# A change to a kernel

A Trainium2 kernel in raw Bass. Each change is traced through the code before it is run; then its result is given, and at the end why.

## The inputs

From the reference program:

~~~python
D_MODEL = 1024
BATCH = 1
SEQ = 256
DEPTH = 1
MIX_WIDTH = 256
CONV_K = 3
GMLP_GROUPS = 4
GMLP_CHUNK = 128
HEAD_DIM = 64
SB_HEADS = MIX_WIDTH // HEAD_DIM
FOX_HEADS = MIX_WIDTH // HEAD_DIM
Q_BLOCK = 128
N_BRANCH = 4
FFN_HIDDEN = -(-8 * D_MODEL // (3 * 256)) * 256
EPS = 1e-6
IN_SPLIT_SIZES = (MIX_WIDTH, MIX_WIDTH, MIX_WIDTH, 2 * MIX_WIDTH, MIX_WIDTH, MIX_WIDTH, MIX_WIDTH,
                  MIX_WIDTH, MIX_WIDTH, MIX_WIDTH, FOX_HEADS, N_BRANCH * D_MODEL)
N_IN = sum(IN_SPLIT_SIZES)
GRID_W = 64
CTX_LEN = 256
N_HEADS = 8
HEAD_DIM_2 = D_MODEL // 16
QK_W = N_HEADS * 2 * HEAD_DIM_2
V_W = N_HEADS * 2 * HEAD_DIM_2
ATTN_SCALE = HEAD_DIM_2 ** -0.5
ROT_FREQS = HEAD_DIM_2 // 4
ROPE_BASE = 10000.0
LAMBDA_STD = 0.1
F_GROUPS = 4
F_GROUP_DIM = D_MODEL // 8
F_W = F_GROUPS * F_GROUP_DIM
Q_OFF = 0
K_OFF = Q_OFF + QK_W
V_OFF = K_OFF + QK_W
F_OFF = V_OFF + V_W
GA_OFF = F_OFF + F_W
GF_OFF = GA_OFF + D_MODEL
PROJ_W = GF_OFF + D_MODEL
N_GROUPS = 4
def setup_inputs(seed=0):
    out = dict(first_inputs(seed))
    for name, value in second_inputs(seed + 1).items():
        if name != "x":
            out[name + "_2"] = value
    return out
def setup_inputs(seed=0):
    import zlib
    import numpy as np
    out = dict(_drawn_inputs(seed))
    spreads = {}
    factors = {'gmlp_ln_g': 5.027,
     'gmlp_ln_b': 8.0,
     'fox_q_norm_g': 7.164,
     'fox_k_norm_g': 6.886,
     'b_mod_2': 3.91,
     'norm1_g_2': 8.0,
     'norm2_g_2': 7.775,
     'lam_q1_2': 64.0,
     'lam_k1_2': 64.0,
     'lam_q2_2': 6.037,
     'lam_k2_2': 5.57,
     'subln_g_2': 8.0,
     'b_router_group_2': 8.0,
     'b_router_expert_2': 8.0,
     'final_g_2': 8.15}
    for name, (base, spread) in spreads.items():
        noise = np.random.default_rng([zlib.crc32(name.encode()), seed]).standard_normal(out[name].shape)
        drawn = base * np.exp(spread * noise) if base else spread * noise
        out[name] = __import__('jax').numpy.asarray(drawn.astype(out[name].dtype))
    for name, factor in factors.items():
        out[name] = (out[name] * factor).astype(out[name].dtype)
    return out
~~~

## The kernel

This version passes the check below. Parts that the changes do not touch are left out, as marked.

~~~python
from contextlib import ExitStack
import numpy as np
import concourse.bass as bass
from concourse import mybir
F32 = mybir.dt.float32
F32R = mybir.dt.float32r
ALU = mybir.AluOpType
ACT = mybir.ActivationFunctionType
AX = mybir.AxisListType
P = 128
D = 1024
SEQ = 256
KT = D // P
TT = SEQ // P
# ... lines 15 to 17 left out
FFN_GROUPS = -(-FFN // 512)
HEADS1 = 4
# ... lines 20 to 25 stand in the diff
COL = 512
SLOT = 4 * COL
RING = 4
# ... lines 29 to 34 left out
def shape_tables():
    i = np.arange(P)
    parts = {}
# ... lines 38 to 41 left out
    strict = (i[:, None] < i[None, :]) * 1.0
# ... lines 43 to 61 left out
    parts["dft_tok"] = dft.reshape(TT, P, 2 * SEQ).transpose(1, 0, 2).reshape(P, -1)
    w = 2 * np.pi * np.outer(i, i) / P
# ... lines 64 to 75 stand in the diff
    ROWS[_name] = (sum(n for _, n in ROWS.values()), _n)
N_ROWS = sum(n for _, n in ROWS.values())
def plan_chunks(a):
    def cols(w, start, n=COL):
        return w[:, start:start + n].rearrange("(k p) n -> p k n", p=P)
# ... lines 81 to 107 left out
    gate, up, down = (a[f"w_exp_{n}_2"][0] for n in ("gate", "up", "down"))
# ... lines 109 to 115 left out
def plan_units(chunks):
    pieces, units, of_chunk = [], [], []
    for c, (name, src) in enumerate(chunks):
        _, ks, n = src.shape
        split = not name.startswith("mod")
        per_piece = 4 if n <= COL else 2
        per_unit = per_piece // 2 if split else per_piece
        maker = None if not split else "dve" if name in ("ffn_g", "ffn_u", "ffn_o", "eg", "eu", "ed") else "pool"
        of_chunk.append([])
        for k0 in range(0, ks, per_piece):
            kn = min(per_piece, ks - k0)
            pieces.append(dict(chunk=c, k0=k0, ks=kn, n=n, units=[]))
# ... lines 128 to 134 stand in the diff
            unit["split"] = counts["split"]
            unit["lo"] = counts[unit["maker"]]
# ... lines 137 to 142 left out
def block_pair_kernel(nc, a, out):
    chunks = plan_chunks(a)
    pieces, units, units_of = plan_units(chunks)
    index = {}
# ... lines 147 to 150 left out
    with ctx:
        def sb(name, shape, dt=F32):
            return ctx.enter_context(nc.sbuf_tensor(name, shape, dt))
        sems = {}
        def sem(name):
            if name not in sems:
# ... lines 157 to 163 stand in the diff
        acts = sb("acts", [P, 10240], F32R)
        arena = sb("arena", [P, 19456])
# ... lines 166 to 169 left out
        bs = sb("bs", [P, 2, P])
        bf = sb("bf", [P, HEADS1])
# ... lines 172 to 177 stand in the diff
        PM = ctx.enter_context(nc.psum_tensor("mix_ps", [P, 4, 512], F32))
        def at(start, *dims):
            n = int(np.prod(dims))
            v = arena[:, start:start + n]
            if len(dims) == 1:
                return v
            names = "abcd"[:len(dims)]
            return v.rearrange(f"p ({' '.join(names)}) -> p {' '.join(names)}", **dict(zip(names, dims)))
        def tab(name, *dims):
            s, n = TABLE_AT[name]
            v = tables[:, s:s + n]
            if not dims:
                return v
            names = "abcd"[:len(dims)]
            return v.rearrange(f"p ({' '.join(names)}) -> p {' '.join(names)}", **dict(zip(names, dims)))
# ... lines 193 to 198 left out
        ident = tab("ident")
        ones = tab("ones")
# ... lines 201 to 203 left out
        SQ, SK, SV = at(8712, 2, SEQ), at(9224, 2, SEQ), at(9736, TT, MIX)
# ... lines 205 to 209 left out
        WS, WST = at(16408, 4, P), at(17432, 4, P)
# ... lines 211 to 220 left out
        QT = at(0, KT, SEQ)
        KTT = at(2048, KT, 2 * SEQ)
# ... lines 223 to 225 left out
        FN = at(14336, TT, COL)
        DT = at(15360, 2, 512)
        PP = at(16384, 2, 2, 512)
        RAW = at(16384, 2, 2, SEQ)
        ROT = at(17408, 2, 2, SEQ)
        AA = at(18432, 2, 512)
        CTX = at(14336, TT, D)
        XN2, JUNK2 = at(16384, TT, D), at(18432, D)
        SB = at(0, KT, P)
        G1 = at(1024, D)
        Y = at(2048, TT, D)
        XN3 = at(4096, TT, D)
        G2 = at(6144, D)
        JUNK3 = at(0, D)
        TF2 = at(8192, KT, SEQ)
        ACC = at(2048, TT, D)
# ... lines 242 to 252 stand in the diff
        fs = st[:, 64:160]
        ds = st[:, 160:208]
        ms = st[:, 208:416]
# ... lines 256 to 269 left out
        lo_made = {"dve": sem("lo_by_vector"), "pool": sem("lo_by_gpsimd")}
        def landed_wait(eng, i):
            eng.wait_ge(landed[i % RING], 16 * (i // RING + 1))
        def after(u, n=3):
# ... lines 274 to 282 left out
        def make_lo(eng, u):
            unit = units[u]
            eng.wait_ge(hi_made, unit["split"] + 1)
            eng.tensor_tensor(part(w_lo, u), raw_unit(u), part(w_hi, u), ALU.subtract).then_inc(lo_made[unit["maker"]], 1)
        step = {}
# ... lines 288 to 294 stand in the diff
            return step["ffn"] + (c if c < 2 else 5 + 3 * (c - 2) if c < 7 else 19)
# ... lines 296 to 299 left out
        made = [sem("pair0_made"), sem("pair1_made")]
        freed = [sem("pair0_freed"), sem("pair1_freed")]
        def pair_wait(eng, p, bank):
            eng.wait_ge(made[p % 2], 2 * (p // 2) + 1 + bank)
        def pair_free_wait(eng, p):
            if p >= 2:
                eng.wait_ge(freed[p % 2], 2 * (p // 2))
        def bank(p, b):
            return PG[:, 2 * (p % 2) + b, :]
        TURN = {"x1": 0, "merged": 1, "x2": 2, "ctx": 3, "x3": 4, "heads": 5, "y2": 6, "x4": 7}
        rows_ready, turned = sem("rows_ready"), sem("turned")
# ... lines 311 to 316 stand in the diff
                return made[p % 2], 2 * (p // 2) + 2
            name = chunks[i][0]
            c = index[name].index(i)
# ... lines 320 to 328 stand in the diff
            unit = units[u]
            if "used" in unit:
                return sem("unit_used"), unit["used"] + 1
            if chunks[unit["chunk"]][0] == "branch":
# ... lines 333 to 349 stand in the diff
            sp.wait_ge(sem("out_sent"), 16 * TT)
        @block.gpsimd
        def _(pool):
            def load(dst, src, name, n=16):
                pool.dma_start(dst, src).then_inc(sem(name), n)
# ... lines 355 to 390 left out
            def lo_up_to(u):
                while at_unit[0] <= u:
                    if units[at_unit[0]]["maker"] == "pool":
                        make_lo(pool, at_unit[0])
                    at_unit[0] += 1
# ... lines 396 to 412 left out
            load(BM[0:1, 0, :], a["b_mod_2"][:, 2 * D:3 * D], "late_in")
            load(BM[0:1, 1, :], a["b_mod_2"][:, 5 * D:6 * D], "late_in")
# ... lines 415 to 424 stand in the diff
            mm = nc.tensor.matmul
# ... lines 426 to 437 left out
            def product(c, outs, first=True, final=True):
                for u in units_of[c]:
                    product_unit(u, outs, first, final)
# ... lines 441 to 473 left out
            pe.wait_ge(sem("tables_in"), 16)
# ... lines 475 to 604 left out
            def whole(c):
                held = sorted({units[u]["piece"] for u in units_of[c]})
                for q in held:
                    landed_wait(pe, q)
                return lambda k: raw(held[k // 4])[:, k % 4, :]
# ... lines 610 to 622 left out
            def up(chunk, p, r):
                pair_free_wait(pe, p)
                product(chunk, four_cols(p, r, tiles=chunks[chunk][1].shape[2] // P))
            def down(r, e):
                return lambda t: tokens(None, t, src=hidden_at(r)[:, e % 2])
# ... lines 628 to 710 left out
            for n in range(N + 2):
                if n < N:
                    c, q = n // 4, n % 4
                    p = step["g2"] + c
                    if q == 0:
                        pair_free_wait(pe, p)
                    product_unit(units_of[index["g2"][c]][q], rows(p, lambda t: tokens(1, t)), True, True)
                    scores(n)
                if 1 <= n <= N:
# ... lines 720 to 736 stand in the diff
            pair_free_wait(pe, p + 1)
            product(index["fo"][0], [(bank(p + half, t), "rows", tokens(None, t, src=four), slice(half * COL, (half + 1) * COL), True,
                                      (made[(p + half) % 2], 1)) for half in range(2) for t in range(TT)])
            cols_ready("heads")
            for half in range(2):
                pair_free_wait(pe, step["y"] + 2 + half)
                product(index["ao"][half], rows(step["y"] + 2 + half, lambda t: tokens(0, t)))
            turn("y2", Y)
            cols_ready("y2")
# ... lines 746 to 770 stand in the diff
            chain = [0]
            def link(ins):
                chain[0] += 1
                ins.then_inc(sem("act_chain"), 1)
                act.wait_ge(sem("act_chain"), chain[0])
            at_unit = [0]
            def hi_up_to(u):
                while at_unit[0] <= min(u, len(units) - 1):
                    if units[at_unit[0]]["maker"]:
                        make_hi(act, at_unit[0])
                    at_unit[0] += 1
            def hi_for(name, c=-1):
                hi_up_to(after(units_of[index[name][c]][-1]))
# ... lines 784 to 786 left out
            def norm_squares(name, src, junk):
                j = NORM[name]
                for t in range(TT):
                    A(junk, src[:, t, :], ACT.Square, accum_out=ss[:, 2 * j + t:2 * j + t + 1]).then_inc(squares, 1)
                    act.wait_ge(squares, 2 * j + t + 1)
            def cols(name, r, full, scale=None, shift=None):
                j = TURN[name]
                for k in range(4, KT):
                    if k % 2 == 0:
                        act.wait_ge(turned, 4 * j + k // 2 + 1)
                    src = PM[:, k // 2, (k % 2) * SEQ:(k % 2 + 1) * SEQ]
# ... lines 798 to 801 left out
                    if shift is not None:
# ... lines 803 to 811 stand in the diff
            act.wait_ge(sem("consts_read"), 2)
            A(silu_c[:, :, 0], feats("c_2", 0, 8), ACT.Silu)
            A(silu_c[:, :, 1], feats("c_ctx_2", 0, 8), ACT.Silu).then_inc(sem("silu_c"), 1)
# ... lines 815 to 975 left out
            for c in range(2):
# ... lines 977 to 980 left out
                act.nop().then_inc(freed[p % 2], 2)
            cols("heads", 0, TF2)
# ... lines 983 to 1012 stand in the diff
        def _(dve):
            V_ = nc.vector
            chain = [0]
            def link(ins):
                chain[0] += 1
                ins.then_inc(sem("vec_chain"), 1)
                dve.wait_ge(sem("vec_chain"), chain[0])
# ... lines 1020 to 1036 left out
            def lo_up_to(u):
                while at_unit[0] <= min(u, len(units) - 1):
                    if units[at_unit[0]]["maker"] == "dve":
                        make_lo(dve, at_unit[0])
                    at_unit[0] += 1
            def lo_for(name, c=-1):
                lo_up_to(after(units_of[index[name][c]][-1]))
# ... lines 1044 to 1046 left out
            def cols(name, r, full, scale=None, shift=None):
                j = TURN[name]
                for k in range(4):
                    if k % 2 == 0:
                        dve.wait_ge(turned, 4 * j + k // 2 + 1)
                    src = PM[:, k // 2, (k % 2) * SEQ:(k % 2 + 1) * SEQ]
                    if scale is None:
                        ins = V_.tensor_copy(full[:, k, :], src)
                    elif shift is None:
# ... lines 1056 to 1061 stand in the diff
                dve.wait_ge(cols_act, j + 1)
                V_.tensor_tensor(place[:, r, 1, 4:KT, :], full[:, 4:KT, :], place[:, r, 0, 4:KT, :], ALU.subtract).then_inc(cols_dve, 1)
# ... lines 1064 to 1079 left out
            dve.wait_ge(sem("tables_in"), 16)
# ... lines 1081 to 1143 left out
            V_.tensor_tensor(T3, T3, tab("strict").unsqueeze(1).to_broadcast([P, 4, 384]), ALU.mult).then_inc(sem("stick_l"), 1)
# ... lines 1145 to 1208 left out
            for half in range(2):
                p = step["out1"] + half
                for t in range(TT):
# ... lines 1212 to 1215 left out
                    V_.nop().then_inc(freed[p % 2], 1)
            lo_for("out1")
            norm_rows("x2", x, XN, True)
# ... lines 1219 to 1224 stand in the diff
                    V_.tensor_tensor(buf[:, 2 * b:2 * b + 2, :], buf[:, 2 * b:2 * b + 2, :],
                                     bank(p, b).rearrange("p (j q) -> p j q", j=2), ALU.mult).then_inc(freed[p % 2], 1 if tiles == 4 else 2)
                dve.wait_ge(freed[p % 2], 2 * (p // 2 + 1))
                split(dst[:, 0, 0:tiles, :], dst[:, 1, 0:tiles, :], buf[:, 0:tiles, :], done)
# ... lines 1229 to 1328 left out
            for half in range(2):
                p = step["out2"] + half
                for t in range(TT):
# ... lines 1332 to 1334 left out
                    V_.tensor_tensor(tmp, G1[:, half * COL:(half + 1) * COL], bank(p, t), ALU.mult).then_inc(freed[p % 2], 1)
                    dve.wait_ge(freed[p % 2], 2 * (p // 2) + t + 1)
# ... lines 1337 to 1343 stand in the diff
                             ALU.add).then_inc(sem("logits_read"), 1)
            dve.wait_ge(sem("logits_read"), 1)
            lg, le = L[:, :, 0:4], L[:, :, 4:20]
            rev = tab("rev").unsqueeze(1).to_broadcast([P, TT, 4])
# ... lines 1348 to 1351 left out
            def first_max(src, top, hot, tmp):
                link(V_.tensor_reduce(top, src, AX.X, ALU.max))
                link(V_.tensor_tensor(hot, src, spread(top), ALU.is_equal))
                link(V_.tensor_tensor(hot, hot, rev, ALU.mult))
                link(V_.tensor_reduce(tmp, hot, AX.X, ALU.max))
# ... lines 1357 to 1363 stand in the diff
                                      ghot[:, t, :].unsqueeze(2).to_broadcast([P, 4, 4]), ALU.mult))
# ... lines 1365 to 1386 left out
            gates = ms[:, 176:208].rearrange("p (t g e) -> p t g e", t=TT, g=4)
# ... lines 1388 to 1421 stand in the diff
        "fox_k_norm_g", "fox_forget_b", "w_branch", "w_out", "norm_ffn_g", "w_ffn_in", "w_ffn_out", "c_2", "ctx_2",
# ... lines 1423 to 1438 left out
~~~

## The check

Each version is built for the chip and then run in the instruction-level simulator with its race detector on. The run must end, and the outputs must be finite and agree with the reference within bounds. A version can fail by a data race, a semaphore race, a deadlock, NaN or inf, wrong values, a read of memory that it has not written, or a refusal by the build. The simulator fills memory that was never written with NaN and refuses most reads of bytes that still belong to an earlier tile. The race detector takes semaphore waits and drains, with what follows from them, as order. Queue order serves between TensorE's matmuls and transposes, except in the row-tile case below; on another engine it does not order a compute instruction's write after an earlier compute instruction's read, whatever the distance. It also counts as data races, when nothing orders them, two engines on one PSUM bank and 32-partition quadrant, reads included; two matmuls from different row tiles of one tiling mode into one bank and quadrant; and two Pool instructions in which different Q7 cores both read or both write the same 16 partitions, the cores being counted from each operand's start partition. A wait on an engine's compute instruction covers its earlier compute instructions. Most reads of SBUF or PSUM bytes last written under another tensor's name are refused, padding included.

## Change 1, to the kernel above

~~~diff
--- before.py
+++ after.py
@@ -20,6 +20,9 @@
 HD = 64
 HEADS2 = 8
 NEXP = 16
+PER_GROUP = 4
+GROUPS = NEXP // PER_GROUP
+WINDOWS = GROUPS + 1
 HID = 512
 EPS = 1e-6
 NEG = -1e30
@@ -64,12 +67,14 @@
     parts["dft_cos"] = np.cos(w) / np.sqrt(P)
     parts["dft_nsin"] = -np.sin(w) / np.sqrt(P)
     parts["rev"] = np.tile(np.array([4.0, 3.0, 2.0, 1.0]), (P, 1))
+    parts["slots"] = np.tile(np.arange(WINDOWS * P), (P, 1))
     at, start = {}, 0
     for name, a in parts.items():
         at[name] = (start, a.shape[1])
         start += a.shape[1]
     return np.concatenate(list(parts.values()), 1).astype(np.float32), at
 TABLES, TABLE_AT = shape_tables()
+RESIDENT = TABLE_AT["slots"][0]
 ROWS = {}
 for _name, _n in (("norm_mix_g", 8), ("norm_ffn_g", 8), ("norm1_g_2", 8), ("norm2_g_2", 8), ("c_2", 8),
                   ("c_ctx_2", 8), ("b_mod_2", 48), ("w_conv", 6)):
@@ -128,7 +133,8 @@
             for k in range(k0, k0 + kn, per_unit):
                 pieces[-1]["units"].append(len(units))
                 of_chunk[c].append(len(units))
-                units.append(dict(piece=len(pieces) - 1, chunk=c, k0=k, ks=min(per_unit, k0 + kn - k), n=n, maker=maker))
+                maker_of = "pool" if name in ("eg", "eu", "ed") and len(of_chunk[c]) == 2 else maker
+                units.append(dict(piece=len(pieces) - 1, chunk=c, k0=k, ks=min(per_unit, k0 + kn - k), n=n, maker=maker_of))
     counts = dict(split=0, dve=0, pool=0, used=0)
     for u, unit in enumerate(units):
         if unit["maker"]:
@@ -157,7 +163,7 @@
                 sems[name] = ctx.enter_context(nc.semaphore(name))
             return sems[name]
         ring = sb("ring", [P, RING * SLOT])
-        tables = sb("tables_sb", [P, TABLES.shape[1]])
+        tables = sb("tables_sb", [P, RESIDENT])
         x = sb("x_sb", [P, TT, D])
         w_hi = sb("w_hi", [P, UNITS * UNIT], F32R)
         w_lo = sb("w_lo", [P, UNITS * UNIT], F32R)
@@ -172,6 +178,7 @@
         rb = sb("rb", [P, 20])
         modT = sb("modT", [P, 4, KT, 2])
         silu_c = sb("silu_c", [P, KT, 2])
+        crowded = sb("crowded", [1, 1], mybir.dt.int32)
         half_root = sb("half_root", [P, 16])
         st = sb("st", [P, 416])
         PG = ctx.enter_context(nc.psum_tensor("gemm_ps", [P, 4, 512], F32))
@@ -242,11 +249,25 @@
         BM = at(16384, 2, D)
         FINAL = at(18432, D)
         wr = at(7168, KT, 20)
-        SL = at(10240, 2, 4, SEQ)
+        JUNK4 = at(10240, D)
+        IOTA = at(7328, WINDOWS * P)
+        ACCG = at(8192, 2, D)
+        SL = at(10240, 2, COL)
+        HROW = at(11264, 2, COL)
+        PICK = at(12288, TT, WINDOWS * P)
+        PICK_T = at(13568, WINDOWS, SEQ)
+        XF = at(14848, KT, P)
+        SLOT_GATES = at(15872, WINDOWS, NEXP)
+        rank = at(15952, TT, 4)
+        place_of = at(15960, 8)
+        XO = at(0, KT, P)
+        HO = at(1024, 4, P)
         place = acts[:, 0:8192].rearrange("p (r h k q) -> p r h k q", r=2, h=2, k=KT)
         four = acts[:, 8192:10240].rearrange("p (h k q) -> p h k q", h=2, k=4)
         def hidden_at(r):
             return acts[:, 4096 * r:4096 * (r + 1)].rearrange("p (b h k q) -> p b h k q", b=2, h=2, k=4)
+        win_T = acts[:, 0:4096].rearrange("p (b h k q) -> p b h k q", b=2, h=2, k=KT)
+        hs = acts[:, 4096:6144].rearrange("p (b h k q) -> p b h k q", b=2, h=2, k=4)
         ss = st[:, 0:16]
         rs = st[:, 16:32]
         gm = st[:, 32:64]
@@ -288,7 +309,7 @@
         n_steps = 0
         for name, n in (("in", 6), ("gate", 8), ("branch", 8), ("out1", 2), ("ffn", 20),
                         ("q", 2), ("k", 4), ("v", 4), ("f", 1), ("g2", 4), ("mod_g1", 2),
-                        ("y", 4), ("out2", 2), ("mod_g2", 2), ("exp", 2 * NEXP)):
+                        ("y", 4), ("out2", 2), ("mod_g2", 2), ("exp", NEXP)):
             step[name] = n_steps
             n_steps += n
         def mod_step(c):
@@ -311,6 +332,23 @@
         cols_dve, cols_act = sem("cols_by_vector"), sem("cols_by_scalar")
         NORM = {"x1": 0, "x2": 1, "ctx": 2, "x3": 3, "x4": 4, "last": 5}
         squares = sem("squares")
+        SIDE = {}
+        for g in range(GROUPS):
+            e = PER_GROUP * g
+            if g >= 1:
+                SIDE[e, "down"] = ("scatter", g - 1, 0)
+                SIDE[e + 1, "up"] = ("scatter", g - 1, 1)
+                SIDE[e + 1, "down"] = ("scatter", g - 1, 2)
+                SIDE[e + 2, "up"] = ("scatter", g - 1, 3)
+            if g + 1 < GROUPS:
+                SIDE[e + 1, "gate"] = ("gather", g + 1, 0)
+                SIDE[e + 2, "down"] = ("gather", g + 1, 1)
+        side_order = [("gather", 0, 0), ("gather", 0, 1)]
+        side_order += [SIDE[e, at_] for e in range(NEXP) for at_ in ("up", "gate", "down") if (e, at_) in SIDE]
+        side_at = {job: j for j, job in enumerate(side_order)}
+        side_made, side_read = sem("side_made"), sem("side_read")
+        def gathers_before(g, half):
+            return 2 * g + half
         block = ctx.enter_context(nc.Block())
         def last_product(i):
             def of_step(p):
@@ -320,9 +358,12 @@
             if name == "ffn_o":
                 return sem("ffn_made"), c + 1
             if name == "ed":
-                return sem("expert_made"), 4 * (c + 1)
+                return sem("expert_made"), 2 * (c + 1)
+            if name in ("eg", "eu"):
+                p = step["exp"] + c
+                return made[p % 2], 2 * (p // 2) + (1 if name == "eg" else 2)
             steps = {"branch": step["branch"] + 4 * c + 3, "k": step["k"] + 2 * c + 1, "v": step["v"] + 2 * c + 1,
-                     "fo": step["y"] + 1, "ao": step["y"] + 2 + c, "eg": step["exp"] + 2 * c, "eu": step["exp"] + 2 * c + 1}
+                     "fo": step["y"] + 1, "ao": step["y"] + 2 + c}
             of = {"ffn_g": gate_step, "ffn_u": up_step, "mod_T": mod_step}
             return of_step(of[name](c) if name in of else steps[name] if name in steps else step[name] + c)
         def unit_done(u):
@@ -333,17 +374,32 @@
                 p = step["branch"] + 4 * index["branch"].index(unit["chunk"]) + unit["k0"] // 2
                 return made[p % 2], 2 * (p // 2) + 2
             return last_product(unit["chunk"])
+        def whole_chunk(half, k=KT):
+            v = ring[:, half * KT * COL:(half + 1) * KT * COL]
+            return v.rearrange("p (k n) -> p k n", k=k)
         @block.sync
         def _(sp):
             for i, q in enumerate(pieces):
                 if i >= RING:
-                    u = pieces[i - RING]["units"][-1]
-                    if units[u]["maker"]:
-                        sp.wait_ge(lo_made[units[u]["maker"]], units[u]["lo"] + 1)
-                    else:
-                        sp.wait_ge(*last_product(units[u]["chunk"]))
+                    for u in pieces[i - RING]["units"]:
+                        if units[u]["maker"]:
+                            sp.wait_ge(lo_made[units[u]["maker"]], units[u]["lo"] + 1)
+                        else:
+                            sp.wait_ge(*last_product(units[u]["chunk"]))
                 src = chunks[q["chunk"]][1][:, q["k0"]:q["k0"] + q["ks"], :]
                 sp.dma_start(raw(i), src).then_inc(landed[i % RING], 16)
+            sp.wait_ge(sem("crowded_ready"), 1)
+            again = sp.value_load(crowded[0:1, 0:1], min_val=0, max_val=1)
+            with sp.If(again == 1):
+                for maker in lo_made:
+                    sp.wait_ge(lo_made[maker], 1 + max(unit["lo"] for unit in units if unit["maker"] == maker))
+                for e in range(NEXP):
+                    if e >= 1:
+                        sp.wait_ge(sem("rest_down"), e)
+                    sp.dma_start(whole_chunk(0), chunks[index["eg"][e]][1]).then_inc(sem("rest_in"), 16)
+                    sp.dma_start(whole_chunk(1), chunks[index["eu"][e]][1]).then_inc(sem("rest_in"), 16)
+                    sp.wait_ge(sem("rest_up"), e + 1)
+                    sp.dma_start(whole_chunk(0, 4), chunks[index["ed"][e]][1]).then_inc(sem("rest_in"), 16)
             for t in range(TT):
                 sp.wait_ge(sem("out_ready"), t + 1)
                 sp.dma_start(out[0, t * P:(t + 1) * P, :], XN3[:, t, :]).then_inc(sem("out_sent"), 16)
@@ -415,10 +471,12 @@
             load(FINAL, a["final_g_2"].rearrange("(o n) -> o n", o=1).partition_broadcast(P), "late_in")
             load(wr[:, :, 0:4], a["w_router_group_2"][0].rearrange("(k p) n -> p k n", p=P), "late_in")
             load(wr[:, :, 4:20], a["w_router_expert_2"][0].rearrange("(k p) n -> p k n", p=P), "late_in")
+            load(IOTA, a["tables"][:, RESIDENT:RESIDENT + WINDOWS * P], "late_in")
             lo_up_to(units_of[index["fo"][0]][-1])
             root(ds[:, 32:48])
             lo_up_to(end_of("out2"))
             norm_roots("x4")
+            lo_up_to(len(units) - 1)
             norm_roots("last")
         @block.tensor
         def _(pe):
@@ -720,17 +778,19 @@
                     probs_turn(n - 1)
                 if n >= 2:
                     heads_out(n - 2)
-            def mod_rows(name, which):
-                for c in range(2):
-                    p = step[name] + c
+            def mod_rows(name, which, c, k0=0, k1=KT):
+                p = step[name] + c
+                if k0 == 0:
                     pair_free_wait(pe, p)
-                    w = whole(index[name][c])
-                    for k in range(KT):
-                        mm(bank(p, 0), SB[:, k, :], w(k), start=(k == 0), stop=False)
-                    pe.wait_ge(sem("late_in"), 80)
+                w = whole(index[name][c])
+                for k in range(k0, k1):
+                    mm(bank(p, 0), SB[:, k, :], w(k), start=(k == 0), stop=False)
+                if k1 == KT:
+                    pe.wait_ge(sem("late_in"), 96)
                     mm(bank(p, 0), ones[0:1, :], BM[0:1, which, c * COL:(c + 1) * COL], start=False, stop=True).then_inc(made[p % 2], 2)
             pe.wait_ge(sem("sb_ready"), 1)
-            mod_rows("mod_g1", 0)
+            for c in range(2):
+                mod_rows("mod_g1", 0, c)
             turn("heads", O)
             p = step["y"]
             pair_free_wait(pe, p)
@@ -746,25 +806,134 @@
             for half in range(2):
                 pair_free_wait(pe, step["out2"] + half)
                 product(index["out2"][half], rows(step["out2"] + half, lambda t: tokens(1, t)))
-            mod_rows("mod_g2", 1)
+            mod_rows("mod_g2", 1, 0)
             turn("x4", XN3)
             cols_ready("x4")
+            pe.wait_ge(cols_act, TURN["x4"] + 1)
             for t in range(TT):
                 for k in range(KT):
                     last = mm(PM[:, 0, t * 20:(t + 1) * 20], TF2[:, k, t * P:(t + 1) * P], wr[:, k, :], start=(k == 0), stop=(k == KT - 1))
             last.then_inc(sem("logits"), 1)
-            up(index["eg"][0], step["exp"], 0)
+            mod_rows("mod_g2", 1, 1, 0, KT // 2)
+            pe.wait_ge(sem("group_hot"), 1)
+            before = tab("strict")[:, 0:P]
+            hot0, hot1 = ms[:, 44:48], ms[:, 48:52]
+            mm(PM[:, 1, 0:4], before, hot0, start=True, stop=True)
+            mm(PM[:, 1, 4:8], ones, hot0, start=True, stop=False)
+            mm(PM[:, 1, 4:8], before, hot1, start=False, stop=True)
+            mm(PM[:, 1, 8:12], ones, hot0, start=True, stop=False)
+            mm(PM[:, 1, 8:12], ones, hot1, start=False, stop=True).then_inc(sem("ranks"), 1)
+            mod_rows("mod_g2", 1, 1, KT // 2, KT)
+            def side(job):
+                kind, g, part_ = job
+                j = side_at[job]
+                if j >= 1:
+                    pe.wait_ge(side_read, j)
+                if kind == "gather":
+                    for i in range(4):
+                        k = 4 * part_ + i
+                        for t in range(TT):
+                            last = mm(PM[:, 3, i * P:(i + 1) * P], XN3[:, t, k * P:(k + 1) * P], PICK[:, t, g * P:(g + 1) * P],
+                                      start=(t == 0), stop=(t == TT - 1))
+                else:
+                    pe.wait_ge(sem("added"), 2 * PER_GROUP * (g + 1))
+                    t, half = part_ // 2, part_ % 2
+                    last = mm(PM[:, 3, :], PICK_T[:, g, t * P:(t + 1) * P], ACCG[:, g % 2, half * COL:(half + 1) * COL], start=True, stop=True)
+                last.then_inc(side_made, 1)
+            pe.wait_ge(sem("picked"), 1)
+            side(("gather", 0, 0))
+            side(("gather", 0, 1))
+            def turned_window(w):
+                return PM[:, w // 2, (w % 2) * SEQ:(w % 2 + 1) * SEQ]
+            for w in range(WINDOWS):
+                for t in range(TT):
+                    nc.tensor.transpose(turned_window(w)[:, t * P:(t + 1) * P], PICK[:, t, w * P:(w + 1) * P], ident)
+            def group_operand(g):
+                return lambda h, k: win_T[:, g % 2, h, k, :]
+            def gate_product(e, units_=None):
+                p = step["exp"] + e
+                outs = [(bank(p, 0), "rows", group_operand(e // PER_GROUP), slice(0, COL), True, (made[p % 2], 1))]
+                for u in units_of[index["eg"][e]][units_ or slice(None)]:
+                    product_unit(u, outs, True, True)
+            def side_after(e, point):
+                if (e, point) in SIDE:
+                    side(SIDE[e, point])
+            pe.wait_ge(sem("xs_ready"), 2)
+            pair_free_wait(pe, step["exp"])
+            gate_product(0)
+            pe.wait_ge(sem("gates_ready"), 1)
+            for w in range(WINDOWS):
+                for t in range(TT):
+                    last = mm(PM[:, 2, SEQ + w * NEXP:SEQ + (w + 1) * NEXP], PICK[:, t, w * P:(w + 1) * P],
+                              ms[:, 176 + t * NEXP:176 + (t + 1) * NEXP], start=(t == 0), stop=(t == TT - 1))
+            last.then_inc(sem("windows_turned"), 1)
             for e in range(NEXP):
-                up(index["eu"][e], step["exp"] + 2 * e + 1, 0)
+                p = step["exp"] + e
+                product(index["eu"][e], [(bank(p, 1), "rows", group_operand(e // PER_GROUP), slice(0, COL), True, (made[p % 2], 1))])
+                side_after(e, "up")
                 if e + 1 < NEXP:
-                    up(index["eg"][e + 1], step["exp"] + 2 * e + 2, 0)
+                    if (e + 1) % PER_GROUP == 0:
+                        pe.wait_ge(sem("xs_ready"), 2 * ((e + 1) // PER_GROUP + 1))
+                    pair_free_wait(pe, p + 1)
+                    gate_product(e + 1, slice(0, 2))
+                if e == 0:
+                    pe.wait_ge(sem("windows_read"), 1)
+                else:
+                    pe.wait_ge(sem("hidden"), e)
+                pe.wait_ge(sem("hidden_rows"), e + 1)
+                for k in range(4):
+                    last = nc.tensor.transpose(PM[:, 2, k * P:(k + 1) * P], HROW[:, e % 2, k * P:(k + 1) * P], ident)
+                last.then_inc(sem("hidden_turned"), 1)
+                if e + 1 < NEXP:
+                    gate_product(e + 1, slice(2, 4))
+                side_after(e, "gate")
                 pe.wait_ge(sem("hidden"), e + 1)
-                if e == 0:
-                    pe.wait_ge(sem("logits_read"), 1)
-                else:
-                    pe.wait_ge(sem("added"), 4 * e)
-                product(index["ed"][e], [(PM[:, 2 * t + half, :], "rows", down(1, e)(t), slice(half * COL, (half + 1) * COL), True,
-                                          (sem("expert_made"), 1)) for t in range(TT) for half in range(2)])
+                if e >= 1:
+                    pe.wait_ge(sem("added"), 2 * e)
+                product(index["ed"][e], [(PM[:, half, :], "rows", lambda h, k: hs[:, e % 2, h, k, :], slice(half * COL, (half + 1) * COL), True,
+                                          (sem("expert_made"), 1)) for half in range(2)])
+                side_after(e, "down")
+            pe.wait_ge(sem("added"), 2 * NEXP)
+            pe.wait_ge(side_read, len(side_order))
+            g = GROUPS - 1
+            for q in range(4):
+                t, half = q // 2, q % 2
+                mm(PM[:, q, :], PICK_T[:, g, t * P:(t + 1) * P], ACCG[:, g % 2, half * COL:(half + 1) * COL], start=True, stop=True).then_inc(sem("last_sums"), 1)
+            pe.wait_ge(sem("crowded_ready"), 1)
+            again = pe.value_load(crowded[0:1, 0:1], min_val=0, max_val=1)
+            with pe.If(again == 1):
+                for p in (step["exp"] + NEXP - 2, step["exp"] + NEXP - 1):
+                    pe.wait_ge(freed[p % 2], 2 * (p // 2 + 1))
+                w = WINDOWS - 1
+                for k in range(KT):
+                    for t in range(TT):
+                        last = mm(PG[:, k // 4, (k % 4) * P:(k % 4 + 1) * P], XN3[:, t, k * P:(k + 1) * P], PICK[:, t, w * P:(w + 1) * P],
+                                  start=(t == 0), stop=(t == TT - 1))
+                last.then_inc(sem("rest_made"), 1)
+                pe.wait_ge(sem("rest_cols"), 1)
+                for e in range(NEXP):
+                    for b in range(2):
+                        pe.wait_ge(sem("rest_in"), 48 * e + 32)
+                        for k in range(KT):
+                            last = mm(PG[:, b, :], XO[:, k, :], whole_chunk(b)[:, k, :], start=(k == 0), stop=(k == KT - 1))
+                    last.then_inc(sem("rest_up"), 1)
+                    pe.wait_ge(sem("rest_hidden"), e + 1)
+                    for k in range(4):
+                        last = nc.tensor.transpose(PM[:, 2, k * P:(k + 1) * P], HROW[:, 0, k * P:(k + 1) * P], ident)
+                    last.then_inc(sem("rest_turned"), 1)
+                    pe.wait_ge(sem("rest_hidden_T"), e + 1)
+                    pe.wait_ge(sem("rest_in"), 48 * (e + 1))
+                    if e >= 1:
+                        pe.wait_ge(sem("rest_added"), e)
+                    for half in range(2):
+                        for k in range(4):
+                            last = mm(PM[:, half, :], HO[:, k, :], whole_chunk(0, 4)[:, k, half * COL:(half + 1) * COL], start=(k == 0), stop=(k == 3))
+                    last.then_inc(sem("rest_down"), 1)
+                pe.wait_ge(sem("rest_added"), NEXP)
+                for q in range(4):
+                    t, half = q // 2, q % 2
+                    last = mm(PG[:, q, :], PICK_T[:, w, t * P:(t + 1) * P], ACCG[:, 0, half * COL:(half + 1) * COL], start=True, stop=True)
+                last.then_inc(sem("rest_sums"), 1)
         @block.scalar
         def _(act):
             A = nc.scalar.activation
@@ -803,9 +972,12 @@
                         kw["bias"] = shift(k)
                         fn = ACT.Identity
                     link(A(full[:, k, :], src, fn, **kw))
-                A(place[:, r, 0, 4:KT, :], full[:, 4:KT, :], ACT.Copy).then_inc(cols_act, 1)
+                if r is None:
+                    act.nop().then_inc(cols_act, 1)
+                else:
+                    A(place[:, r, 0, 4:KT, :], full[:, 4:KT, :], ACT.Copy).then_inc(cols_act, 1)
             act.dma_start(x[:, :, :], a["x"][0].rearrange("(t p) d -> p t d", p=P)).then_inc(sem("x_in"), 16)
-            act.dma_start(tables[:, :], a["tables"]).then_inc(sem("tables_in"), 16)
+            act.dma_start(tables[:, :], a["tables"][:, 0:RESIDENT]).then_inc(sem("tables_in"), 16)
             act.wait_ge(sem("x_in"), 16)
             norm_squares("x1", x, JUNK)
             hi_up_to(3)
@@ -983,30 +1155,72 @@
             hi_for("ao", 1)
             cols("y2", 1, TF2)
             hi_for("out2", 1)
-            for c in range(2):
+            def second_gate(c):
                 p = step["mod_g2"] + c
                 pair_wait(act, p, 1)
                 A(G2[:, c * COL:(c + 1) * COL], bank(p, 0), ACT.Copy).then_inc(sem("g2_rows"), 1)
                 act.wait_ge(sem("g2_rows"), c + 1)
                 act.nop().then_inc(freed[p % 2], 2)
             act.wait_ge(sem("x_3"), 4)
-            norm_squares("x4", x, JUNK3)
-            cols("x4", 0, TF2, scale=lambda k: modT[:, 3, k, 0:1], shift=lambda k: modT[:, 2, k, 0:1])
+            norm_squares("x4", x, JUNK4)
+            second_gate(0)
+            cols("x4", None, TF2, scale=lambda k: modT[:, 3, k, 0:1], shift=lambda k: modT[:, 2, k, 0:1])
+            hi_up_to(units_of[index["eg"][0]][-1])
+            def side(job):
+                kind, g, half = job
+                if kind == "scatter":
+                    return
+                n = gathers_before(g, half)
+                if n >= 2:
+                    act.wait_ge(sem("xs_ready"), n - 1)
+                if g >= 2:
+                    p = step["exp"] + PER_GROUP * (g - 1) - 1
+                    pair_wait(act, p, 1)
+                act.wait_ge(side_made, side_at[job] + 1)
+                for i in range(4):
+                    k = 4 * half + i
+                    ins = A(XF[:, k, :], PM[:, 3, i * P:(i + 1) * P], ACT.Identity, scale=modT[:, 3, k, 0:1], bias=modT[:, 2, k, 0:1])
+                    if i < 3:
+                        link(ins)
+                ins.then_inc(side_read, 1)
+                act.wait_ge(side_read, side_at[job] + 1)
+                A(win_T[:, g % 2, 0, 4 * half:4 * half + 4, :], XF[:, 4 * half:4 * half + 4, :], ACT.Copy).then_inc(sem("xs_hi"), 1)
+            def side_after(e, point):
+                if (e, point) in SIDE:
+                    side(SIDE[e, point])
             act.wait_ge(sem("route_d"), 1)
             A(ms[:, 80:88], ms[:, 72:80], ACT.Exp).then_inc(sem("route_e"), 1)
+            second_gate(1)
+            side(("gather", 0, 0))
+            side(("gather", 0, 1))
+            hi_for("eg", 0)
             act.wait_ge(sem("route_r"), 1)
             A(ms[:, 130:132], ms[:, 128:130], ACT.Exp).then_inc(sem("route_e"), 1)
             for e in range(NEXP):
-                p = step["exp"] + 2 * e
-                hi_for("eg", e)
+                p = step["exp"] + e
+                pair_wait(act, p, 0)
                 if e >= 2:
-                    act.wait_ge(sem("hidden"), e - 1)
-                for b in range(2):
-                    pair_wait(act, p, b)
-                    A(SL[:, e % 2, 2 * b:2 * b + 2, :], bank(p, b), ACT.Silu).then_inc(sem("exp_silu"), 1)
-                    act.wait_ge(sem("exp_silu"), 2 * e + b + 1)
-                    act.nop().then_inc(freed[p % 2], 1)
-            hi_up_to(len(units))
+                    act.wait_ge(sem("hidden_rows"), e - 1)
+                A(SL[:, e % 2, :], bank(p, 0), ACT.Silu).then_inc(sem("exp_silu"), 1)
+                act.wait_ge(sem("exp_silu"), e + 1)
+                act.nop().then_inc(freed[p % 2], 1)
+                hi_for("eu", e)
+                side_after(e, "up")
+                act.wait_ge(sem("hidden_turned"), e + 1)
+                if e >= 2:
+                    act.wait_ge(sem("expert_made"), 2 * (e - 1))
+                A(hs[:, e % 2, 0, :, :], PM[:, 2, :].rearrange("p (k q) -> p k q", k=4), ACT.Copy).then_inc(sem("hidden_hi"), 1)
+                if e + 1 < NEXP:
+                    hi_for("eg", e + 1)
+                side_after(e, "gate")
+                hi_for("ed", e)
+                side_after(e, "down")
+            act.wait_ge(sem("crowded_ready"), 1)
+            again = act.value_load(crowded[0:1, 0:1], min_val=0, max_val=1)
+            with act.If(again == 1):
+                for e in range(NEXP):
+                    act.wait_ge(sem("rest_up"), e + 1)
+                    A(SL[:, 0, :], PG[:, 0, :], ACT.Silu).then_inc(sem("rest_silu"), 1)
             act.wait_ge(sem("x_4"), 2)
             norm_squares("last", x, JUNK3)
         @block.vector
@@ -1056,6 +1270,9 @@
                         ins = V_.tensor_scalar(full[:, k, :], src, scale(k), None, ALU.mult)
                     else:
                         ins = V_.tensor_scalar(full[:, k, :], src, scale(k), shift(k), ALU.mult, ALU.add)
+                if r is None:
+                    ins.then_inc(cols_dve, 2)
+                    return
                 link(ins)
                 link(V_.tensor_copy(place[:, r, 0, 0:4, :], full[:, 0:4, :]))
                 V_.tensor_tensor(place[:, r, 1, 0:4, :], full[:, 0:4, :], place[:, r, 0, 0:4, :], ALU.subtract).then_inc(cols_dve, 1)
@@ -1219,6 +1436,12 @@
             for c in range(2):
                 modulation(c)
             cols("x2", 1, TF, scale=lambda k: feat("norm_ffn_g", k))
+            def first_gather():
+                lo_up_to(units_of[index["eg"][0]][-1])
+                for half in range(2):
+                    dve.wait_ge(sem("xs_hi"), half + 1)
+                    V_.tensor_tensor(win_T[:, 0, 1, 4 * half:4 * half + 4, :], XF[:, 4 * half:4 * half + 4, :], win_T[:, 0, 0, 4 * half:4 * half + 4, :],
+                                     ALU.subtract).then_inc(sem("xs_ready"), 1)
             def hidden(p, buf, dst, tiles, done):
                 for b in range(tiles // 2):
                     pair_wait(dve, p, b)
@@ -1337,7 +1560,7 @@
                     V_.tensor_tensor(xs, xs, tmp, ALU.add).then_inc(sem("x_3"), 1)
                     dve.wait_ge(sem("x_3"), 2 * half + t + 1)
             norm_rows("x4", x, XN3, True)
-            cols("x4", 0, TF2, scale=lambda k: modT[:, 3, k, 0:1], shift=lambda k: modT[:, 2, k, 0:1])
+            cols("x4", None, TF2, scale=lambda k: modT[:, 3, k, 0:1], shift=lambda k: modT[:, 2, k, 0:1])
             dve.wait_ge(sem("logits"), 1)
             L = ms[:, 0:40].rearrange("p (t n) -> p t n", t=TT)
             V_.tensor_tensor(L, PM[:, 0, 0:40].rearrange("p (t n) -> p t n", t=TT), rb[:, :].unsqueeze(1).to_broadcast([P, TT, 20]),
@@ -1357,7 +1580,31 @@
                 link(V_.tensor_tensor(hot, hot, spread(tmp), ALU.is_equal))
             gmax, ghot, t1 = small(40, 1), small(44, 4), small(42, 1)
             first_max(lg, gmax, ghot, t1)
+            V_.nop().then_inc(sem("group_hot"), 1)
             V_.tensor_tensor(small(72, 4), lg, spread(gmax), ALU.subtract).then_inc(sem("route_d"), 1)
+            first, late, flag = place_of[:, 0:2], place_of[:, 2:4], place_of[:, 4:5]
+            order, slot = place_of[:, 5:7], st[:, 48:50]
+            link(V_.tensor_tensor(rank, ghot, rev, ALU.mult))
+            link(V_.tensor_reduce(first, rank, AX.X, ALU.add))
+            link(V_.tensor_scalar(first, first, -P, GROUPS * P, ALU.mult, ALU.add))
+            dve.wait_ge(sem("ranks"), 1)
+            link(V_.tensor_tensor(rank, PM[:, 1, 0:8].rearrange("p (t g) -> p t g", t=TT), ghot, ALU.mult))
+            link(V_.tensor_reduce(flag, PM[:, 1, 8:12], AX.X, ALU.max))
+            link(V_.tensor_reduce(order, rank, AX.X, ALU.add))
+            link(V_.tensor_scalar(late, order, P, None, ALU.is_ge))
+            link(V_.tensor_tensor(slot, first, order, ALU.add))
+            link(V_.tensor_scalar(first, first, -1.0, (GROUPS - 1) * P, ALU.mult, ALU.add))
+            link(V_.tensor_tensor(first, first, late, ALU.mult))
+            link(V_.tensor_tensor(slot, slot, first, ALU.add))
+            dve.wait_ge(sem("late_in"), 96)
+            for t in range(TT):
+                ins = V_.tensor_scalar(PICK[:, t, :], IOTA, slot[:, t:t + 1], None, ALU.is_equal)
+                if t < TT - 1:
+                    link(ins)
+            ins.then_inc(sem("picked"), 1)
+            link(V_.tensor_scalar(flag, flag, P, None, ALU.is_gt))
+            V_.tensor_copy(crowded[0:1, 0:1], flag[0:1, :]).then_inc(sem("crowded_ready"), 1)
+            first_gather()
             prod = ms[:, 144:176].rearrange("p (t g e) -> p t g e", t=TT, g=4)
             for t in range(TT):
                 link(V_.tensor_tensor(prod[:, t], le[:, t, :].rearrange("p (g e) -> p g e", g=4),
@@ -1388,34 +1635,105 @@
             for t in range(TT):
                 link(V_.tensor_tensor(gates[:, t], ghot[:, t, :].unsqueeze(2).to_broadcast([P, 4, 4]),
                                       h1[:, t, :].unsqueeze(1).to_broadcast([P, 4, 4]), ALU.mult))
-            def add_expert(e):
-                for t in range(TT):
-                    g = ms[:, 176 + t * NEXP + e:177 + t * NEXP + e]
-                    for half in range(2):
-                        n = 4 * e + 2 * t + half
-                        dve.wait_ge(sem("expert_made"), n + 1)
-                        acc = ACC[:, t, half * COL:(half + 1) * COL]
-                        if e >= 1:
-                            dve.wait_ge(sem("added"), n - 3)
-                        if e == 0:
-                            V_.tensor_scalar(acc, PM[:, 2 * t + half, :], g, None, ALU.mult).then_inc(sem("added"), 1)
+            V_.nop().then_inc(sem("gates_ready"), 1)
+            def side(job):
+                kind, g, q = job
+                j = side_at[job]
+                if kind == "gather":
+                    n = gathers_before(g, q)
+                    dve.wait_ge(sem("xs_hi"), n + 1)
+                    V_.tensor_tensor(win_T[:, g % 2, 1, 4 * q:4 * q + 4, :], XF[:, 4 * q:4 * q + 4, :], win_T[:, g % 2, 0, 4 * q:4 * q + 4, :],
+                                     ALU.subtract).then_inc(sem("xs_ready"), 1)
+                    return
+                dve.wait_ge(side_made, j + 1)
+                to_tokens(g, q, PM[:, 3, :]).then_inc(side_read, 1)
+            def to_tokens(g, q, src):
+                t, half = q // 2, q % 2
+                acc = ACC[:, t, half * COL:(half + 1) * COL]
+                if g == 0:
+                    return V_.tensor_copy(acc, src)
+                if g < GROUPS:
+                    dve.wait_ge(side_read, side_at["scatter", g - 1, q] + 1)
+                return V_.tensor_tensor(acc, acc, src, ALU.add)
+            def side_after(e, point):
+                if (e, point) in SIDE:
+                    side(SIDE[e, point])
+            def add_expert(acc_rows, e, window, waits, done):
+                gate = SLOT_GATES[:, window, e:e + 1]
+                for half in range(2):
+                    waits(half)
+                    acc = acc_rows[:, half * COL:(half + 1) * COL]
+                    if e % PER_GROUP == 0 and window < GROUPS or e == 0:
+                        ins = V_.tensor_scalar(acc, PM[:, half, :], gate, None, ALU.mult)
+                    else:
+                        ins = V_.scalar_tensor_tensor(acc, PM[:, half, :], gate, acc, ALU.mult, ALU.add)
+                    done(ins, half)
+            dve.wait_ge(sem("windows_turned"), 1)
+            link(V_.tensor_copy(PICK_T[:, 0:4, :].rearrange("p (b w) q -> p b (w q)", b=2), PM[:, 0:2, :]))
+            link(V_.tensor_copy(PICK_T[:, 4, :], PM[:, 2, 0:SEQ]))
+            link(V_.tensor_copy(SLOT_GATES.rearrange("p w e -> p (w e)"), PM[:, 2, SEQ:SEQ + WINDOWS * NEXP]))
+            V_.nop().then_inc(sem("windows_read"), 1)
+            for e in range(NEXP):
+                p = step["exp"] + e
+                lo_for("eu", e)
+                dve.wait_ge(sem("exp_silu"), e + 1)
+                pair_wait(dve, p, 1)
+                if e >= 2:
+                    dve.wait_ge(sem("hidden_turned"), e - 1)
+                V_.tensor_tensor(HROW[:, e % 2, :], SL[:, e % 2, :], bank(p, 1), ALU.mult).then_inc(sem("hidden_rows"), 1)
+                dve.wait_ge(sem("hidden_rows"), e + 1)
+                V_.nop().then_inc(freed[p % 2], 1)
+                side_after(e, "up")
+                dve.wait_ge(sem("hidden_hi"), e + 1)
+                V_.tensor_tensor(hs[:, e % 2, 1, :, :], PM[:, 2, :].rearrange("p (k q) -> p k q", k=4), hs[:, e % 2, 0, :, :],
+                                 ALU.subtract).then_inc(sem("hidden"), 1)
+                if e + 1 < NEXP:
+                    lo_for("eg", e + 1)
+                side_after(e, "gate")
+                lo_for("ed", e)
+                def waits(half):
+                    dve.wait_ge(sem("expert_made"), 2 * e + half + 1)
+                    if e >= 1:
+                        dve.wait_ge(sem("added"), 2 * e + half - 1)
+                add_expert(ACCG[:, e // PER_GROUP % 2, :], e, e // PER_GROUP, waits, lambda ins, half: ins.then_inc(sem("added"), 1))
+                side_after(e, "down")
+            for q in range(4):
+                dve.wait_ge(sem("last_sums"), q + 1)
+                link(to_tokens(GROUPS - 1, q, PM[:, q, :]))
+            dve.wait_ge(sem("crowded_ready"), 1)
+            again = dve.value_load(crowded[0:1, 0:1], min_val=0, max_val=1)
+            with dve.If(again == 1):
+                dve.wait_ge(sem("rest_made"), 1)
+                for k in range(KT):
+                    ins = V_.tensor_scalar(XO[:, k, :], PG[:, k // 4, (k % 4) * P:(k % 4 + 1) * P],
+                                           modT[:, 3, k, 0:1], modT[:, 2, k, 0:1], ALU.mult, ALU.add)
+                    if k < KT - 1:
+                        link(ins)
+                ins.then_inc(sem("rest_cols"), 1)
+                for e in range(NEXP):
+                    dve.wait_ge(sem("rest_silu"), e + 1)
+                    V_.tensor_tensor(HROW[:, 0, :], SL[:, 0, :], PG[:, 1, :], ALU.mult).then_inc(sem("rest_hidden"), 1)
+                    dve.wait_ge(sem("rest_turned"), e + 1)
+                    V_.tensor_copy(HO, PM[:, 2, :].rearrange("p (k q) -> p k q", k=4)).then_inc(sem("rest_hidden_T"), 1)
+                    dve.wait_ge(sem("rest_down"), e + 1)
+                    def rest_done(ins, half):
+                        if half == 0:
+                            link(ins)
                         else:
-                            V_.scalar_tensor_tensor(acc, PM[:, 2 * t + half, :], g, acc, ALU.mult, ALU.add).then_inc(sem("added"), 1)
-            for e in range(NEXP):
-                lo_for("eu", e)
-                dve.wait_ge(sem("exp_silu"), 2 * e + 2)
-                if e >= 2:
-                    dve.wait_ge(sem("expert_made"), 4 * (e - 1))
-                hidden(step["exp"] + 2 * e + 1, SL[:, e % 2], hidden_at(1)[:, e % 2], 4, "hidden")
-                lo_for("ed", e)
-                add_expert(e)
-            dve.wait_ge(sem("added"), 4 * NEXP)
+                            ins.then_inc(sem("rest_added"), 1)
+                            dve.wait_ge(sem("rest_added"), e + 1)
+                    add_expert(ACCG[:, 0, :], e, WINDOWS - 1, lambda half: None, rest_done)
+                dve.wait_ge(sem("rest_sums"), 1)
+                for q in range(4):
+                    V_.tensor_tensor(ACC[:, q // 2, (q % 2) * COL:(q % 2 + 1) * COL], ACC[:, q // 2, (q % 2) * COL:(q % 2 + 1) * COL],
+                                     PG[:, q, :], ALU.add).then_inc(sem("rest_out"), 1)
+                dve.wait_ge(sem("rest_out"), 4)
             dve.wait_ge(sem("g2_rows"), 2)
             for t in range(TT):
                 link(V_.tensor_tensor(ACC[:, t, :], ACC[:, t, :], G2, ALU.mult))
                 V_.tensor_tensor(x[:, t, :], x[:, t, :], ACC[:, t, :], ALU.add).then_inc(sem("x_4"), 1)
             norm_rows("last", x, XN3, False)
-            dve.wait_ge(sem("late_in"), 80)
+            dve.wait_ge(sem("late_in"), 96)
             for t in range(TT):
                 V_.tensor_tensor(XN3[:, t, :], XN3[:, t, :], FINAL, ALU.mult).then_inc(sem("out_ready"), 1)
 _INS = ["x", "norm_mix_g", "w_in", "w_conv", "w_spatial", "b_spatial", "gmlp_ln_g", "gmlp_ln_b", "fox_q_norm_g",
~~~

### Trace

1. Inventory in diff order.
 - Constants GROUPS=4, WINDOWS=5; table "slots" (640 columns) appended last; RESIDENT is its start, so `tables_sb` keeps its old width.
 - `maker_of`: the second unit of each eg/eu/ed chunk goes to Pool.
 - `crowded` [1,1] int32; new arena views JUNK4, IOTA, ACCG, SL, HROW, PICK, PICK_T, XF, SLOT_GATES, rank, place_of, XO, HO; `win_T`, `hs` in acts.
 - "exp" has 16 steps instead of 32; SIDE jobs with `side_made`/`side_read`; `last_product` for eg, eu, ed.
 - SP: ring wait over all units, then a conditional second pass. Pool: IOTA load, late `lo_up_to`.
 - PE, ACT, DVE: ranks, gathers, windows, expert loop, conditional overflow window.

2. Arena sums. wr is 7168+160=7328; IOTA 7328+640=7968. ACCG 8192..10240, SL 10240..11264, HROW ..12288, PICK 12288+1280=13568, PICK_T +1280=14848, XF +1024=15872, SLOT_GATES +80=15952, rank ..15960, place_of ..15968, below BM at 16384. ACC 2048..4096, XN3 4096..6144, G2 6144..7168. ACCG lies over TF2, whose last reader is the logits product, which DVE waits for. JUNK4 shares with SL on one engine, with `squares` waits between. XO covers SB and JUNK3, HO covers G1. `win_T` is 2*2*8*128=4096 and `hs` 2048 columns: both fit. Who last used 7328..7968 and PICK's bytes stands in left-out lines (223 to 225, and Pool's waits before wr's load).

3. Late loads: six DMAs of 16 make 96, and PE and DVE wait 96. Does anything still rely on 80? Both printed waits were changed. DVE's IOTA read stands behind `dve.wait_ge(sem("late_in"), 96)`.

4. Lo makers. eg: 8 k-slices, pieces of 4, units of 2; `len(of_chunk[c]) == 2` is tested after the append, so unit 1 is Pool's. ed: pieces of 2, units of 1, unit 1 again. Each first piece therefore has a DVE and a Pool reader; SP's `for u in pieces[i - RING]["units"]` waits for both. The `lo` index counts per maker and each engine takes its units in order. Overwriting a `w_lo` slot is ordered through `hi_made`, provided the left-out `make_hi` waits on `unit_done`.

5. x4 columns with r=None: DVE's fourth instruction adds 2 to `cols_dve`, covering the three before it; ACT's columns are linked before its nop. DVE no longer waits for ACT, but PE has `pe.wait_ge(cols_act, TURN["x4"] + 1)`. Logits, bank 1 and bank 3 are thus free of readers.

6. Ranks. `group_hot` follows a linked result. In bank 1 the start of columns 4:8 clears bits, yet 0:4 is already complete; each group's accumulation is consecutive. For group 2, first=(2)(-128)+512=256. With order 5 the slot is 261. With order 130, late=1: 256+130+(384-256)=514, window 4, slot 2. At most one group exceeds 128, by at most 128, so window 4 suffices. The inner layout of "strict" is left out, but either triangle gives distinct ranks.

7. Start-up for a cycle: DVE waits `ranks`; PE needs only `group_hot` and the first half of mod_g2 1. DVE then waits `xs_hi`; ACT produces it after `route_d`, `second_gate(1)` and `side_made`. PE reaches the gathers after `picked`, which DVE issued before `first_gather`. ACT's eg0 hi parts are made before `route_d`; ring slots of eg0 come from mod_g2 0, already multiplied. The second Exp waits on `route_r`, after `first_gather`. No cycle.

8. Windows: transposes go to banks 0, 0, 1, 1 and 2[0:256]; `picked` follows DVE's reads of logits and ranks. Slot gates go to bank 2 at 256..336. DVE copies after `windows_turned`, and PE next touches bank 2 after `windows_read`, bank 0 after `hidden`. DVE's copies are linked, so its nop is a valid signal.

9. Pairs. At e=0, p=step: gate raises made by 1, up by 1; ACT waits 2*(p//2)+1 and DVE +2. ACT and DVE each free 1. Can ACT's free of p+2 stand for DVE's free of p? Gate p+2 itself needs both frees of p, so no. e=15 follows the same numbers, and the mod_g2 pairs free 2 each.

10. Loop, e=0: up(0), half of gate(1), wait `hidden_rows` 1, transposes, rest of gate(1), wait `hidden` 1, down. Half of gate(1) before the transposes needs eg1 units 0 and 1; `lo_for("eu", 0)` and `hi_for("eu", 0)` run `after(..., n=3)` past eu0, which by its default reaches them if chunks are queued in consumption order; that function's body and the chunk order are left out. At e=7, HROW[1] waits `hidden_turned` 6, i.e. expert 5; SL[1] waits `hidden_rows` 6; hs[1] waits `expert_made` 12, i.e. expert 5 done. All match.
 Bank 2: ACT reads, then DVE after `hidden_hi`, and PE after `hidden` e. Banks 0 and 1: PE waits `added` 2e. The accumulator read waits `added` 2e+half-1, exactly the previous expert's half.

11. Side jobs. Order: gathers (0,0), (0,1), then (1,gate), (2,down), (4,down), (5,up), (5,gate), (5,down), (6,up), (6,down) and on; PE visits points in that order. Bank 3 is protected by `side_read` j, and two engines increment it, but job j+1 starts only after j+1 is reached, so no other increment can meet the wait. XF's half at n=4 waits `xs_ready` 3, the subtraction n=2. `win_T[0]` for group 2 waits up of expert 3. ACCG[0] rewritten by expert 8 comes after `expert_made`, behind the scatter on PE.

12. Tail: PE waits `added` 32 and all `side_read`, writes banks 0 to 3; DVE adds each after `last_sums`. In the conditional pass, `rest_in` at 48e+32 needs both in-flight loads; the third is issued after `rest_up` and its wait is 48(e+1). Is the ring free? SP waits the final lo counts. PG is free by both `freed` waits. XO's write follows `rest_made`; HO's rewrite follows `rest_down`; SL[0]'s rewrite follows `rest_hidden` through PE. `e == 0` initialises ACCG[0] for window 4. All four engines wait `crowded_ready` before loading the flag.

13. Operands. Each new DVE instruction has at most one PSUM input: the Trainium skill's PSUM page says a second would read as zeros. Pool receives SBUF only. Matmul outputs stay within one bank. Unfilled slots gather zero, give the finite shift vector, and are gated by 0.

14. Weighing: no fault was found on the printed lines. The riskiest access is PE's rewriting of bank 2 each expert while ACT and DVE both read it; `pe.wait_ge(sem("hidden"), e)` closes it through `hidden_hi`. Remaining doubt rests on left-out lookahead, arena users and the conditional branches. The forecast is a pass.

Verdict before the run: it passes the check (chance of passing: 73 in 100).

### Result

The version deadlocked.

~~~text
DeadlockException: Deadlock detected!
simulate(): machine quiescent with 16 timeline(s) still parked — deadlock:
  Core 0: DVE waits for an instruction of its own.
  The program has branches, so an instruction said to be still to come may never run.
  Core 0: DVE is stuck at I-12236 (TensorTensor, kernel.py:1734): vec_chain (Sem229) is 215 and must be >= 238.
~~~

## Trying a fix

DVE stands in `link`: `vec_chain` is 215, its wait asks 238. `chain[0]` counts while the kernel is built, whereas `vec_chain` rises only for instructions that run. The change put links inside `with dve.If(again == 1):`, 7 for `XO` (k below 7) and 16 for half 0 in `rest_done`, together 23 = 238 - 215. The branch was not taken, so the first link after it, likely the `ACC` by `G2` product, had raised the semaphore to 215 but waits for 238. Resetting `chain[0]` would let the taken path pass its later waits early. The branch must therefore leave `vec_chain` alone and count on semaphores used only inside it. `rest_cols` and `rest_added` serve, with PE's waits rescaled. The printed branches of SP, PE and ACT raise only `rest_` semaphores.

~~~diff
--- before.py
+++ after.py
@@ -911,5 +911,5 @@
                                   start=(t == 0), stop=(t == TT - 1))
                 last.then_inc(sem("rest_made"), 1)
-                pe.wait_ge(sem("rest_cols"), 1)
+                pe.wait_ge(sem("rest_cols"), KT)
                 for e in range(NEXP):
                     for b in range(2):
@@ -925,10 +925,10 @@
                     pe.wait_ge(sem("rest_in"), 48 * (e + 1))
                     if e >= 1:
-                        pe.wait_ge(sem("rest_added"), e)
+                        pe.wait_ge(sem("rest_added"), 2 * e)
                     for half in range(2):
                         for k in range(4):
                             last = mm(PM[:, half, :], HO[:, k, :], whole_chunk(0, 4)[:, k, half * COL:(half + 1) * COL], start=(k == 0), stop=(k == 3))
                     last.then_inc(sem("rest_down"), 1)
-                pe.wait_ge(sem("rest_added"), NEXP)
+                pe.wait_ge(sem("rest_added"), 2 * NEXP)
                 for q in range(4):
                     t, half = q // 2, q % 2
@@ -1708,7 +1708,6 @@
                     ins = V_.tensor_scalar(XO[:, k, :], PG[:, k // 4, (k % 4) * P:(k % 4 + 1) * P],
                                            modT[:, 3, k, 0:1], modT[:, 2, k, 0:1], ALU.mult, ALU.add)
-                    if k < KT - 1:
-                        link(ins)
-                ins.then_inc(sem("rest_cols"), 1)
+                    ins.then_inc(sem("rest_cols"), 1)
+                    dve.wait_ge(sem("rest_cols"), k + 1)
                 for e in range(NEXP):
                     dve.wait_ge(sem("rest_silu"), e + 1)
@@ -1718,9 +1717,6 @@
                     dve.wait_ge(sem("rest_down"), e + 1)
                     def rest_done(ins, half):
-                        if half == 0:
-                            link(ins)
-                        else:
-                            ins.then_inc(sem("rest_added"), 1)
-                            dve.wait_ge(sem("rest_added"), e + 1)
+                        ins.then_inc(sem("rest_added"), 1)
+                        dve.wait_ge(sem("rest_added"), 2 * e + half + 1)
                     add_expert(ACCG[:, 0, :], e, WINDOWS - 1, lambda half: None, rest_done)
                 dve.wait_ge(sem("rest_sums"), 1)
~~~

No link remains inside the branch, so both paths leave `vec_chain` equal to `chain[0]`. Inside, `rest_cols` ends at 8 and `rest_added` at 32, which PE now awaits as `KT`, `2 * e` and `2 * NEXP`. Every former wait is kept and no semaphore is added. The run had got through the expert loop and the last sums. What remains is the final norm, values, and any race reported only at the end; a pass is likely. Chance of passing: 85 in 100.

The patched version passed the check.

The run confirms that a skipped branch no longer holds DVE; it was not run on a chip. The patch cures the fault: both paths leave `vec_chain` level with `chain[0]`. Inside the branch every DVE instruction that was linked is still waited for. As the flag was 0, the rescaled PE waits rest on counting, 8 and 32, not on the run.

## Why change 1 failed

The deciding rule: a wait whose number is counted while the kernel is built holds only if every increment in that number executes. An increment inside a runtime branch may count only toward waits that are reached only when it runs, unless the skipped path makes up the same count. The rule comes from the code and the message.

Before the change DVE's printed code had no runtime branch, so each traced `link` also ran and the two counts stayed in step.

A chip would hang too whenever the flag is 0: the Trainium skill's page on debugging hangs lists unsatisfiable semaphore waits as a cause (not run).

The trace in hindsight. Step 12 went wrong. It walked the conditional pass only as taken, checking `rest_in`, `rest_up`, `rest_down` and the flag load, and never traced the untaken path, although that is the one met when no group exceeds 128 tokens.

The lines were printed: `link(ins)` under `if k < KT - 1:` and `link(ins)` in `rest_done`, both inside the branch, DVE's `link` with its `dve.wait_ge(sem("vec_chain"), chain[0])`, which takes a Python number, and the later `link` on ACC and G2. Any `link` inside the branch with another after it shows the deadlock, without knowing the starting count.

Step 14 named the conditional branches as a doubt but tied it to no line. The other semaphores raised inside the branches are the `rest_` ones, and their printed waits stand inside too, so they survive a skip. The 96 of step 3, the shared pieces of step 4 and the expert-loop values of step 10 hold on recount.

To carry over. When a change adds a runtime branch, trace it both taken and skipped: a helper that advances a build-time counter inside it must not share its semaphore with waits after the branch, unless both paths raise that semaphore by the same amount.
